# A change to a kernel

A Trainium2 kernel in raw Bass for eight cores. Each change is traced through the code before it is run; then its result is given, and at the end why.

## The inputs

From the reference program:

~~~python
D_MODEL = 1024
BATCH = 8
SEQ = 2048
DEPTH = 2
DEC_BATCH = 128
DEC_SEQ = 1
CHUNK = 128
D_A = D_MODEL
GMLP_HEADS = 4
GMLP_HEAD_DIM = D_A // GMLP_HEADS
D_B = D_MODEL
SSM_GROUP = 16
SSM_GROUPS = D_B // SSM_GROUP
SSM_STATE = 64
D_FF = 4 * D_MODEL
N_IN = 2 * D_A + D_B + 2 * D_MODEL
EPS = 1e-6
def setup_inputs(seed: int = 0) -> dict:
    key = jax.random.key(seed)
    ks = jax.random.split(key, 32)
    f32 = jnp.float32
    nrm = lambda k, shape, s: jax.random.normal(k, shape, f32) * s
    lam_im = jnp.tile(math.pi * jnp.arange(SSM_STATE, dtype=f32)[None, None, :], (DEPTH, SSM_GROUPS, 1))
    return {
        "x_prompt": nrm(ks[0], (BATCH, SEQ, D_MODEL), 1.0),
        "x_sample": nrm(ks[1], (DEC_BATCH, DEC_SEQ, D_MODEL), 1.0),
        "c_prompt": nrm(ks[2], (BATCH, D_MODEL), 1.0),
        "c_sample": nrm(ks[3], (DEC_BATCH, D_MODEL), 1.0),
        "state_ssm_re": nrm(ks[4], (DEPTH, DEC_BATCH, SSM_GROUPS, SSM_STATE), 0.5),
        "state_ssm_im": nrm(ks[5], (DEPTH, DEC_BATCH, SSM_GROUPS, SSM_STATE), 0.5),
        "w_ada": nrm(ks[6], (DEPTH, D_MODEL, 6 * D_MODEL), 0.5 * D_MODEL ** -0.5),
        "b_ada": nrm(ks[7], (DEPTH, 6 * D_MODEL), 0.01),
        "g_norm1": 1.0 + nrm(ks[8], (DEPTH, D_MODEL), 0.05),
        "g_norm2": 1.0 + nrm(ks[9], (DEPTH, D_MODEL), 0.05),
        "w_in": nrm(ks[10], (DEPTH, D_MODEL, N_IN), D_MODEL ** -0.5),
        "g_v": 1.0 + nrm(ks[11], (DEPTH, D_A), 0.05),
        "w_spatial": nrm(ks[12], (DEPTH, GMLP_HEADS, CHUNK, CHUNK), CHUNK ** -0.5),
        "b_spatial": 1.0 + nrm(ks[13], (DEPTH, GMLP_HEADS, CHUNK), 0.1),
        "lam_re": -0.5 * jnp.exp(nrm(ks[14], (DEPTH, SSM_GROUPS, SSM_STATE), 0.05)),
        "lam_im": lam_im,
        "log_dt": jax.random.uniform(ks[15], (DEPTH, SSM_GROUPS), f32, math.log(1e-3), math.log(1e-1)),
        "b_re": nrm(ks[16], (DEPTH, SSM_GROUPS, SSM_STATE, SSM_GROUP), (2 * SSM_GROUP) ** -0.5),
        "b_im": nrm(ks[17], (DEPTH, SSM_GROUPS, SSM_STATE, SSM_GROUP), (2 * SSM_GROUP) ** -0.5),
        "c_re": nrm(ks[18], (DEPTH, SSM_GROUPS, SSM_GROUP, SSM_STATE), (2 * SSM_STATE) ** -0.5),
        "c_im": nrm(ks[19], (DEPTH, SSM_GROUPS, SSM_GROUP, SSM_STATE), (2 * SSM_STATE) ** -0.5),
        "d_skip": nrm(ks[20], (DEPTH, D_B), 1.0),
        "w_glu": nrm(ks[21], (DEPTH, D_B, D_B), D_B ** -0.5),
        "b_glu": nrm(ks[22], (DEPTH, D_B), 0.01),
        "w_out": nrm(ks[23], (DEPTH, D_MODEL, D_MODEL), D_MODEL ** -0.5),
        "w_ff1": nrm(ks[24], (DEPTH, D_MODEL, D_FF), D_MODEL ** -0.5),
        "w_ff2": nrm(ks[25], (DEPTH, D_FF, D_MODEL), D_FF ** -0.5),
        "g_final": 1.0 + nrm(ks[26], (D_MODEL,), 0.05),
    }
~~~

## The kernel

This version passes the check below. Parts that the changes do not touch are left out, as marked.

~~~python
import numpy as np
import contextlib
import concourse.bass as bass
import concourse.mybir as mybir
from concourse.bass_utils import run_bass_kernel_spmd
F32 = mybir.dt.float32
BF16 = mybir.dt.bfloat16
I32 = mybir.dt.int32
AF = mybir.ActivationFunctionType
ALU = mybir.AluOpType
D = 1024
NT = 2064
TT = [(0, 416), (416, 416), (832, 416), (1248, 416), (1664, 400)]
TU = [(0, 512), (512, 512), (1024, 512), (1536, 512), (2048, 16)]
UP = [0, 1, 2, 3, 4]
DOWN = [4, 3, 2, 1, 0]
DEPTH = 2
# ... lines 18 to 22 left out
        self.sem = sem
        self.n = 0
        self.seen = seen
        self.now = {}
    def one(self, key=None):
        self.n += 1
        self.now[key] = self.n
        return 1
    def dma(self, key=None):
        self.n += 16
        self.now[key] = self.n
        return 16
    def at(self, key):
        return self.seen[key] if self.seen else 1
# ... lines 37 to 40 left out
    def wait_ge(self, sig, value):
        if value > self.met.get(sig, 0):
            self.h.wait_ge(sig.sem, value)
            self.met[sig] = value
# ... lines 45 to 50 left out
    def take(self, e, sig, key):
        b = self.n % 8
        self.n += 1
        if self.user[b] is not None:
            old, k = self.user[b]
            e.wait_ge(old, old.at(k))
        self.user[b] = (sig, key)
        self.holding[key] = self.tiles[b]
        return self.tiles[b]
def advance(steps, n):
    for _ in range(n):
        next(steps, None)
# ... lines 63 to 88 left out
def build_once(seen):
# ... lines 90 to 113 left out
    Bre_d = din("Bre", [DEPTH, 128, 512])
    Bim_d = din("Bim", [DEPTH, 128, 512])
    Cre_d = din("Cre", [DEPTH, 128, 512])
    Cim_d = din("Cim", [DEPTH, 128, 512])
# ... lines 118 to 127 left out
    tc_d = dscratch("tctab", [DEPTH, 8, 128, 2560], BF16)
# ... lines 129 to 131 left out
    x32 = sb("x32", [128, 8 * NT], F32)
    hb = sb("hb", [128, 8 * NT], BF16)
    bA = sb("bA", [128, 8 * NT], BF16)
    bB = sb("bB", [128, 8 * NT], BF16)
    wts = sb("wts", [128, NWS, 8, 512], BF16)
    arena = sb("arena", [128, 2048], F32)
    aux = sb("aux", [128, 2080], F32)
    tb = sb("tb", [128, 4, 512], BF16)
# ... lines 140 to 143 left out
    epsb = sb("epsb", [128, 1], F32)
# ... lines 145 to 156 left out
    pst = [st.enter_context(nc.psum_tensor("ps%d" % i, [128, 512], F32)) for i in range(8)]
    nrm = [aux[:, 416 * i:416 * i + 416] for i in range(2)]
# ... lines 159 to 165 left out
    Hst = x32[:, 8256:16448].bitcast(BF16).rearrange("p (g r a i w) -> p g r a i w", g=32, r=2, a=4, i=32)
# ... lines 167 to 173 left out
    h0b = hb[:, 0:1024].rearrange("p (g r t) -> p g r t", g=32, r=2)
    vs_bf = arena[0:16, 1536:2048].bitcast(BF16)
    E = [arena[:, 256 * i:256 * i + 256] for i in range(8)]
    Ec = [arena[:, 0:1024].rearrange("p (k i n) -> p i k n", k=4, i=4)[:, i, :, :] for i in range(4)]
# ... lines 178 to 187 stand in the diff
        sigs[name] = Sig(st.enter_context(nc.semaphore(name)), seen.setdefault(name, {}))
        return sigs[name]
    mm_done = sig("mm_done")
    act_done = sig("act_done")
    dve_done = sig("dve_done")
# ... lines 193 to 201 left out
    sin_ld = sig("sin_ld")
    cin_ld = sig("cin_ld")
    tab_st = [sig("tab_st%d" % i) for i in range(4)]
# ... lines 205 to 214 left out
    banks = Banks(pst)
    pst_of = banks.holding
# ... lines 217 to 219 left out
        t0, tn = TT[ti]
# ... lines 221 to 229 left out
    AR, AI, CR, CI, A8R, A8I, ABR, ABI = (s5c[:, i, :] for i in range(8))
    LAST = {"S": 4, "V": 16, "U": 4, "GA": 4, "GB": 4, "GLU": 4, "OUT": 0, "fu0": 0}
    def half_units(name):
        return [(m, ti) for half in range(2) for ti in UP for m in range(4 * half, 4 * half + 4)]
    def wsrc(key):
# ... lines 235 to 238 left out
        if name in ("U", "V", "S", "GA", "GB"):
            base = {"U": 0, "V": 1024, "S": 2048, "GA": 3072, "GB": 4096}[name]
# ... lines 241 to 259 left out
    def _(h):
# ... lines 261 to 273 left out
        def ada(l, b):
# ... lines 275 to 277 left out
            bank = banks.take(e, dve_done, ("mod", l, b))
# ... lines 279 to 282 left out
            ins.then_inc(mm_done.sem, mm_done.one(("mod", l, b)))
        def stat(N, ti):
            t0, tn = TT[ti]
            bank = banks.take(e, act_done, ("rms", N, ti))
# ... lines 287 to 291 left out
            ins.then_inc(mm_done.sem, mm_done.one(("st", N, ti)))
# ... lines 293 to 295 left out
                e.wait_ge(dve_done, dve_done.at(("hs", N)))
        def s_tile(l, slots, ti, m0=0, m1=8):
# ... lines 298 to 304 stand in the diff
            hb_ready(("n2", l), ti)
            for m in range(8):
                bank = banks.take(e, act_done, ("fu0", l, m, ti))
                project(bank, slots[m // 4], m % 4, hb, t0, tn, ("fu0", l, m, ti))
        def out_tile(l, slots, ti):
            t0, tn = TT[ti]
            e.wait_ge(dve_done, dve_done.at(("GLU", l, 7, ti)))
            for m in range(8):
                bank = banks.take(e, dve_done, ("OUT", l, m, ti))
                project(bank, slots[m // 4], m % 4, bB, t0, tn, ("OUT", l, m, ti))
        def fd3_tile(l, slots, ti):
            t0, tn = TT[ti]
            e.wait_ge(dve_done, dve_done.at(("fu3", l, 7, ti)))
            for m in range(8):
                bank = banks.take(e, dve_done, ("fd3", l, m, ti))
# ... lines 320 to 358 left out
        def states(l):
            if l:
                e.wait_ge(gw_ld, gw_ld.at(l))
# ... lines 362 to 368 stand in the diff
                bq = [banks.take(e, act_done if q % 2 == 0 else dve_done, ("Q", l, k, q)) for q in range(4)]
                for j in range(8):
                    for ri in range(2):
                        for q in range(4):
# ... lines 373 to 376 left out
                            if j == 7 and ri == 1:
                                ins.then_inc(mm_done.sem, mm_done.one(("Q", l, k, q)))
            bq = [banks.take(e, dve_done, ("ssm", l, q)) for q in range(4)]
            for k in range(8):
                for ri in range(2):
                    for q in range(4):
# ... lines 383 to 385 left out
                        if k == 7 and ri == 1:
                            ins.then_inc(mm_done.sem, mm_done.one(("ssm", l, q)))
        def v_half(l, cb):
            s = weights(("V", l, cb))
            for i in range(17):
                rows = 128 if i < 16 else 16
                bank = banks.take(e, act_done, ("V", l, cb, i))
# ... lines 393 to 396 left out
        def mix(l, m, ti):
            t0, tn = TU[ti]
            hh = m // 2
            bank = banks.take(e, dve_done, ("mix", l, m, ti))
# ... lines 401 to 409 left out
            ins.then_inc(mm_done.sem, mm_done.one(("mix", l, m, ti)))
        def u_half(l, half):
            s = weights(("U", l, half))
            units = [(m, ti) for ti in UP for m in range(4 * half, 4 * half + 4)]
            for n in range(len(units) + 2):
                if n < len(units):
                    m, ti = units[n]
                    t0, tn = TU[ti]
                    bank = banks.take(e, act_done, ("U", l, m, ti))
# ... lines 419 to 421 left out
        def gate_half(l, name, half):
            s = weights((name, l, half))
            for ti in UP:
                t0, tn = TT[ti]
                for m in range(4 * half, 4 * half + 4):
                    bank = banks.take(e, act_done, (name, l, m, ti))
# ... lines 428 to 432 left out
        def kernel_of(l, k):
            s = weights(("tc", l, k))
            W, Bb = tc_view(s)
            bank = banks.take(e, act_done, ("zs", l, k - 1)) if k else banks.take(e, dve_done, ("ktd", l, 0))
# ... lines 437 to 441 left out
            ins.then_inc(mm_done.sem, mm_done.one(("kt", l, k)))
            kt_bank[l, k] = bank
            return s
        def s5_out(l, s0):
            s = s0
            for k in range(8):
# ... lines 448 to 457 left out
                for b in range(4):
                    for tau in range(2 * b + 2):
                        lo = max(tau, 2 * b)
# ... lines 461 to 467 stand in the diff
                            for q in range(4):
                                p = slice(32 * q, 32 * q + 32)
                                ins = h.matmul(yb[b][p, 256 * i2:256 * i2 + 256], lhsT=W[:, 2 * b + i2 + 1, q, ri, :],
                                               rhs=Hst[:, 4 * k + q, ri, :, :, :].rearrange("p a i w -> p a w i"),
                                               start=False, stop=False, skip_group_check=True, tile_position=(0, 32 * q))
                    ins.then_inc(mm_done.sem, mm_done.one(("y", l, k, b)))
# ... lines 474 to 484 left out
                ins.then_inc(mm_done.sem, mm_done.one(("y", l, k, 4)))
                s = s_next
        def glu_half(l, half):
            s = weights(("GLU", l, half))
            for ti in UP:
                t0, tn = TT[ti]
                for m in range(4 * half, 4 * half + 4):
                    e.wait_ge(act_done, act_done.at(("zs", l, 7)))
                    bank = banks.take(e, act_done, ("GLU", l, m, ti))
                    project(bank, s, m % 4, bA, t0, tn, ("GLU", l, m, ti))
        def up_half(l, name, half):
            s = weights((name, l, half))
            for ti in UP:
                t0, tn = TT[ti]
                for m in range(4 * half, 4 * half + 4):
                    bank = banks.take(e, act_done, (name, l, m, ti))
                    project(bank, s, m % 4, hb, t0, tn, (name, l, m, ti))
        def down_half(l, name, half):
            s = weights((name, l, half))
            g = int(name[2])
            for ti in UP:
                t0, tn = TT[ti]
                e.wait_ge(dve_done, dve_done.at(("fu%d" % g, l, 7, 0 if g == 0 else ti)))
                for m in range(4 * half, 4 * half + 4):
                    bank = banks.take(e, dve_done, (name, l, m, ti))
# ... lines 510 to 540 left out
    def coef_act(e, h, l):
# ... lines 542 to 544 left out
        h.activation(out=sml(2), in_=sml(2), func=AF.Exp).then_inc(act_done.sem, act_done.one(("dt", l)))
        e.wait_ge(dve_done, dve_done.at(("lr", l)))
        h.activation(out=sml(5), in_=sml(3), func=AF.Exp).then_inc(act_done.sem, act_done.one(("er", l)))
        e.wait_ge(dve_done, dve_done.at(("ang", l)))
        h.activation(out=arena[:, 96 * 8:96 * 10], in_=arena[:, 96 * 8:96 * 10], func=AF.Sin, scale=6.28318).then_inc(
            act_done.sem, act_done.one(("sin", l)))
        e.wait_ge(dve_done, dve_done.at(("coef", l)))
        for i in range(4):
            h.dma_start(out=ac_d[l, :, i, :], in_=sml(12 + i)[0:64, 32:96]).then_inc(ac_st.sem, ac_st.dma(l))
# ... lines 554 to 562 stand in the diff
                G = (E0[5], E0[6])
            else:
                e.wait_ge(dve_done, dve_done.at(("wc", 0, 1, tau)))
                G = (E0[2], E0[3]) if tau % 2 == 0 else (E0[0], E0[1])
            for g2 in range(2):
                for ri in range(2):
                    expand(h, v[:, :, :, ri, 16 * g2:16 * g2 + 16], G[ri], g2 + (2 if ri == 1 and tau >= 0 else 0)).then_inc(
# ... lines 570 to 577 stand in the diff
            e.wait_ge(dve_done, dve_done.at(("gw", 0, 1, tau)))
            G = (Ec0[6], Ec0[7]) if tau % 2 == 0 else (Ec0[2], Ec0[3])
            for g2 in range(2):
                for ri in range(2):
                    expand(h, GW[:, :, tau, ri, 64 * g2:64 * g2 + 64], G[ri], 4 + g2).then_inc(act_done.sem, act_done.one(("gw", 0, 1, tau)))
            yield
    def gen_act(e, h, l):
        n_out = [0]
        def stage_slot():
            i = n_out[0] % 2
            n_out[0] += 1
# ... lines 589 to 595 stand in the diff
        yield
        for part, hf in (("s", 0), ("c", 0), ("c", 1), ("s", 1)):
            cols = slice(256 * hf, 256 * hf + 256)
            if part == "s":
                if hf == 0:
                    e.wait_ge(ac_st, ac_st.at(l))
                    e.wait_ge(dve_done, dve_done.at(("powers", l)))
                else:
                    e.wait_ge(dve_done, dve_done.at(("gw", l, 1, 7)))
                    e.wait_ge(act_done, act_done.at(("gw", l, 1, 7)))
                for i, src in enumerate((Bre_d, Bim_d, Cre_d, Cim_d)):
                    h.dma_start(out=E[i], in_=src[l, :, cols]).then_inc(sin_ld.sem, sin_ld.dma((l, hf)))
                for tau in range(-1, 9):
                    i, slot = stage_slot()
                    v = slot.rearrange("p (g r m) -> p g r m", g=16, r=2)
                    if tau < 0:
                        e.wait_ge(dve_done, dve_done.at(("bb", l, hf)))
                        G = (E[5], E[6])
                    else:
                        e.wait_ge(sin_ld, sin_ld.at((l, hf)))
                        e.wait_ge(dve_done, dve_done.at(("wc", l, hf, tau)))
# ... lines 617 to 621 left out
                            ins.then_inc(act_done.sem, act_done.one(("wc", l, hf, tau)))
                    e.wait_ge(act_done, act_done.at(("wc", l, hf, tau)))
                    base = 2304 if tau < 0 else 256 * tau
# ... lines 625 to 627 left out
            else:
# ... lines 629 to 634 left out
                for g in range(8):
                    src = ac_d[l:l + 1, 8 * g + 4 * hf:8 * g + 4 * hf + 4, :, :].rearrange("o k i n -> o (k i n)")
# ... lines 637 to 639 left out
                for tau in range(8):
                    e.wait_ge(dve_done, dve_done.at(("gw", l, hf, tau)))
                    G = (Ec[6], Ec[7]) if tau % 2 == 0 else (Ec[2], Ec[3])
                    i, slot = stage_slot()
# ... lines 644 to 646 left out
                            expand(h, v[:, :, ri, 64 * g2:64 * g2 + 64], G[ri], 4 + g2).then_inc(act_done.sem, act_done.one(("gw", l, hf, tau)))
                    e.wait_ge(act_done, act_done.at(("gw", l, hf, tau)))
                    h.dma_start(out=gw_d[4 * hf:4 * hf + 4, :, 256 * tau:256 * tau + 256].rearrange("k p n -> p k n"),
                                in_=slot.rearrange("p (k n) -> p k n", k=4)).then_inc(tab_st[i].sem, tab_st[i].dma("gw"))
                    yield
    def gen_dve(e, h, l, parts):
        def sml(i):
            return arena[:, 96 * i:96 * i + 96]
        def last():
            e.wait_ge(dve_done, dve_done.n)
        def tt(out, in0, in1, op, key=None):
            h.tensor_tensor(out=out, in0=in0, in1=in1, op=op).then_inc(dve_done.sem, dve_done.one(key))
# ... lines 659 to 668 left out
        def cmul(o_re, o_im, s_re, s_im, f_re, f_im, t1, t2, key):
            tt(o_im, s_re, f_im, ALU.mult)
            tt(o_re, s_im, f_re, ALU.mult)
            n = dve_done.n
            tt(t1, s_re, f_re, ALU.mult)
            tt(t2, s_im, f_im, ALU.mult)
            e.wait_ge(dve_done, n)
            tt(o_im, o_im, o_re, ALU.add)
            last()
            tt(o_re, t1, t2, ALU.subtract, key)
        def coefficients():
# ... lines 680 to 726 left out
            h.tensor_copy(out=A8R, in_=a_r[:, 0:32]).then_inc(dve_done.sem, dve_done.one())
            h.tensor_copy(out=A8I, in_=a_i[:, 0:32]).then_inc(dve_done.sem, dve_done.one())
# ... lines 729 to 731 left out
            h.tensor_copy(out=ABR, in_=A8R).then_inc(dve_done.sem, dve_done.one())
            h.tensor_copy(out=ABI, in_=A8I).then_inc(dve_done.sem, dve_done.one())
# ... lines 734 to 736 left out
        for part, hf in parts:
# ... lines 738 to 740 left out
            elif part == "s":
                if l:
                    v = [x.rearrange("p (g h) -> p g h", g=16) for x in E]
                    f = [s5c[:, i, 16 * hf:16 * hf + 16].unsqueeze(2).to_broadcast([128, 16, 16]) for i in range(4)]
                else:
                    v = E0
# ... lines 747 to 753 stand in the diff
                for tau in range(1, 9):
                    (sr, si), (o_r, o_i) = ((v[2], v[3]), (v[0], v[1])) if tau % 2 else ((v[0], v[1]), (v[2], v[3]))
                    e.wait_ge(act_done, act_done.at(("wc", l, hf, tau - 2)))
                    last()
                    cmul(o_r, o_i, sr, si, f[0], f[1], v[4], v[7], ("wc", l, hf, tau))
                    yield
            else:
                e.wait_ge(cin_ld, cin_ld.at((l, hf)))
# ... lines 762 to 764 left out
                a_re, a_im, c_re, c_im, b_re, b_im, g_re, g_im = Ec if l else Ec0
# ... lines 766 to 783 left out
    def _(h):
# ... lines 785 to 787 left out
        def own(key):
            e.wait_ge(act_done, act_done.at(key))
# ... lines 790 to 796 left out
        def done(ins, key):
            ins.then_inc(act_done.sem, act_done.one(key))
# ... lines 799 to 801 left out
        def norm_squares(N, order, j):
            ti = order[j]
            t0, tn = TT[ti]
# ... lines 805 to 812 stand in the diff
                else:
                    name, l = ("OUT", N[1]) if N[0] == "n2" else ("fd3", N[1] - 1)
                    e.wait_ge(dve_done, dve_done.at(("x", name, l, 4) if ti == 4 else (name, l, k, ti)))
                done(h.activation(out=bufk(hb, k, t0, tn), in_=xt(ti)[:, k, :], func=AF.Square), ("sq", N, ti, k))
        def norm_root(N, order, j):
            ti = order[j]
            t0, tn = TT[ti]
            e.wait_ge(mm_done, mm_done.at(("st", N, ti)))
            if j >= 2:
                e.wait_ge(dve_done, dve_done.at(("nd", N, order[j - 2])))
# ... lines 823 to 829 stand in the diff
            sh, sc = (0, 8) if N[0] == "n1" else (24, 32)
            hc = hcols(ti)
            for k in range(8):
                e.wait_ge(dve_done, dve_done.at(("xr", N, ti, k)))
                done(h.activation(out=bufk(hb, k, t0, hc), in_=tmp[(8 * j + k) % 3][:, 0:hc], func=AF.Identity, scale=mod[:, sc + k, 0:1],
# ... lines 835 to 844 stand in the diff
            t0, tn = TT[ti]
            e.wait_ge(mm_done, mm_done.at((name, l, m, ti)))
            slot = tb_slot((name, l, m, ti))
            done(h.activation(out=slot[:, 0:tn], in_=pst_of[name, l, m, ti][:, 0:tn], func=AF.Relu), (name, l, m, ti))
# ... lines 849 to 851 left out
        def states(l):
# ... lines 853 to 855 left out
            e.wait_ge(dve_done, dve_done.at(("nd", ("n1", l), 4)))
            for k in range(8):
                for q in (0, 2):
                    e.wait_ge(mm_done, mm_done.at(("Q", l, k, q)))
                    done(h.activation(out=states_of(k, q), in_=pst_of["Q", l, k, q][:].rearrange("p (r w i) -> p r w i", w=2, i=32), func=AF.Copy),
                         ("Q", l, k, q))
        def v_square(l, cb, i):
            rows = 128 if i < 16 else 16
            src = vtm[:, 1024 * i + 512 * cb:1024 * i + 512 * cb + 512] if i < 16 else vs32[:, 512 * cb:512 * cb + 512]
# ... lines 865 to 870 stand in the diff
                    e.wait_ge(mm_done, mm_done.at(("V", l, cb, i)))
                    p = pst_of["V", l, cb, i]
                    c = slice(512 * cb, 512 * cb + 512)
                    if i < 16:
                        if i == 8 and cb == 0:
                            e.wait_ge(ss_st, ss_st.at(l))
                        done(h.activation(out=vtm[:, 1024 * i + 512 * cb:1024 * i + 512 * cb + 512], in_=p[:, :], func=AF.Gelu_apprx_tanh),
                             ("vg", l, cb, i))
                    else:
                        e.wait_ge(dve_done, dve_done.at(("wc", l, 1, 8)))
                        done(h.activation(out=vs32[:, c], in_=p[0:16, :], func=AF.Gelu_apprx_tanh), ("vg", l, cb, i))
                        done(h.activation(out=vs_bf[:, c], in_=p[0:16, :], func=AF.Gelu_apprx_tanh), ("vgb", l, cb))
                    act_done.now["V", l, cb, i] = act_done.n
                    if before:
                        v_square(l, *before)
# ... lines 886 to 889 left out
        def scaled_matrices(l, half, ti):
            e.wait_ge(dve_done, dve_done.at(("WI", l)))
            e.wait_ge(dve_done, dve_done.at(("nd", ("n1", l), 4)))
            for C in range(4 * ti, 4 * ti + 4):
                if half:
                    e.wait_ge(mm_done, mm_done.at(("mix", l, 3, ti)))
                done(h.activation(out=wsR[:, C, :, :], in_=wsm[:, 2 * half:2 * half + 2, :], func=AF.Identity, scale=vrs[:, C:C + 1]),
                     ("wsR", l, half, C))
        def u_stage(l):
            for half in range(2):
                scaled_matrices(l, half, 0)
                for ti in UP:
                    if ti < 3:
                        scaled_matrices(l, half, ti + 1)
                    t0, tn = TU[ti]
                    for m in range(4 * half, 4 * half + 4):
# ... lines 906 to 919 stand in the diff
        def kernel_evac(l, k):
            e.wait_ge(mm_done, mm_done.at(("kt", l, k)))
            e.wait_ge(pool_done, pool_done.at(("zero", l)))
            for q in range(4):
                p = slice(32 * q, 32 * q + 32)
                done(h.activation(out=KTx[p, k % 4, 1:8, 32 * q:32 * q + 32], in_=kt_bank[l, k][p, 32:256].rearrange("p (t m) -> p t m", t=7),
# ... lines 926 to 932 stand in the diff
                    done(h.activation(out=place(k, 2 * b, 2), in_=pst_of["z", l, k, b][:].rearrange("p (i b c) -> p i b c", i=2, b=16),
                                      func=AF.Gelu_apprx_tanh), ("z", l, k, b))
                e.wait_ge(mm_done, mm_done.at(("y", l, k, 4)))
                done(h.activation(out=bA[:, k * NT + 2048:k * NT + 2064], in_=pst_of["zs", l, k][:, 256:272], func=AF.Gelu_apprx_tanh),
                     ("zs", l, k))
        def glu_stage(l):
            for m, ti in half_units("GLU"):
                t0, tn = TT[ti]
                e.wait_ge(mm_done, mm_done.at(("GLU", l, m, ti)))
                slot = tb_slot(("GLU", l, m, ti))
                done(h.activation(out=slot[:, 0:tn], in_=pst_of["GLU", l, m, ti][:, 0:tn], func=AF.Sigmoid,
                                  bias=vec_sb[:, l, 72 + m:73 + m]), ("GLU", l, m, ti))
        def between(N, order, after):
# ... lines 946 to 953 left out
            norm_b(N, order, 4)
# ... lines 955 to 962 stand in the diff
        done(h.activation(out=cs_bf[:], in_=c_sb, func=AF.Silu), "cs")
        coef_act(e, h, 0)
        N = ("n1", 0)
        norm_a(N, UP, 0)
        e.wait_ge(const_ld, const_ld.at("all"))
        for_states, for_features = first_act_s(e, h), first_act_c(e, h)
        advance(for_states, 3)
        advance(for_features, 6)
        norm_b(N, UP, 0)
        advance(for_features, 2)
# ... lines 973 to 984 stand in the diff
            u_stage(l)
            ga_stage(l)
# ... lines 987 to 992 stand in the diff
            gen = gen_act(e, h, l + 1) if l + 1 < DEPTH else iter(())
            n = 0
            for name in FFN[1:7]:
                for m, ti in half_units(name):
# ... lines 997 to 1008 left out
    def _(h):
        e = Eng(h)
        def last():
            e.wait_ge(dve_done, dve_done.n)
        def own(key):
            e.wait_ge(dve_done, dve_done.at(key))
        def done(ins, key=None):
            ins.then_inc(dve_done.sem, dve_done.one(key))
        def tt(out, in0, in1, op, key=None):
            done(h.tensor_tensor(out=out, in0=in0, in1=in1, op=op), key)
        def modulation(l, b):
            m0 = 4 * b
            e.wait_ge(mm_done, mm_done.at(("mod", l, b)))
            tt(mod[:, m0:m0 + 4, :], pst_of["mod", l, b][:, 0:68].rearrange("p (m n) -> p m n", n=17),
               vec_sb[:, l, m0:m0 + 4].unsqueeze(2).to_broadcast([128, 4, 17]), ALU.add, ("mod", l, b))
            if b in (2, 3, 8, 9):
                g0 = 48 + m0 - 8 if b < 4 else 56 + m0 - 32
                last()
                done(h.scalar_tensor_tensor(out=mod[:, m0:m0 + 4, :], in0=mod[:, m0:m0 + 4, :], scalar=1.0,
                                            in1=vec_sb[:, l, g0:g0 + 4].unsqueeze(2).to_broadcast([128, 4, 17]), op0=ALU.add, op1=ALU.mult),
                     ("scale", l, b))
        def norm(N, order, j):
# ... lines 1031 to 1048 stand in the diff
                last()
                tt(smp[:], xt(4)[:, :, 384:400], r[:, 384:400].unsqueeze(1).to_broadcast([128, 8, 16]), ALU.mult)
# ... lines 1051 to 1055 left out
        def resid_unit(name, l, gate, m, ti):
# ... lines 1057 to 1059 left out
            e.wait_ge(mm_done, mm_done.at((name, l, m, ti)))
# ... lines 1061 to 1067 left out
        def resid_tile(name, l, gate, ti):
# ... lines 1069 to 1071 left out
                resid_unit(name, l, gate, m, ti)
            if ti == 4:
# ... lines 1074 to 1083 stand in the diff
            for i in range(5):
                if l:
                    e.wait_ge(xs_st[i], xs_st[i].at(l - 1))
            for k in range(8):
                for q in (1, 3):
                    e.wait_ge(mm_done, mm_done.at(("Q", l, k, q)))
                    done(h.tensor_copy(out=states_of(k, q), in_=pst_of["Q", l, k, q][:].rearrange("p (r w i) -> p r w i", w=2, i=32)), ("Q", l, k, q))
        def sample_states(l):
            e.wait_ge(pool_done, pool_done.at(("hT", l)))
            v = lambda t: t.rearrange("p (k q n) -> p q k n", k=8, q=4)
            for q in range(4):
                e.wait_ge(mm_done, mm_done.at(("ssm", l, q)))
                tt(v(Ssm)[:, q], pst_of["ssm", l, q][:, 0:256].rearrange("p (k n) -> p k n", k=8), v(h0f)[:, q], ALU.add, ("ssm", l, q))
        def scan(l):
            v = lambda i: arena[:, 512 * i:512 * i + 512].rearrange("p (g r b) -> p g r b", g=32, r=2)
            Hs, T13, T24 = v(0), v(1), v(2)
            Qb = [Hst[:, :, :, :, i, :] for i in range(32)]
# ... lines 1101 to 1106 stand in the diff
            for i in range(1, 32):
                last()
                tt(T13, Hs, bc(A8R, 8), ALU.mult)
                yield
# ... lines 1111 to 1125 left out
            for b in range(1, 8):
# ... lines 1127 to 1137 left out
                tt(Cc[:, :, 1, :], Ta[:, :, 1, :], Tb[:, :, 0, :], ALU.add)
                yield
            if l:
                e.wait_ge(sp_st, sp_st.at(l - 1))
# ... lines 1142 to 1165 stand in the diff
            tt(wsm[:], wsm[:], tmask[:].unsqueeze(1).to_broadcast([128, 4, 128]), ALU.mult, ("wsm", l))
        def v_finish(l):
            e.wait_ge(act_done, act_done.at(("vq", l, 1, 16)))
            tt(vrs[:], vss[:, 0, :], vss[:, 1, :], ALU.add)
# ... lines 1170 to 1179 left out
        def u_mixed(l, m, ti):
# ... lines 1181 to 1183 left out
            e.wait_ge(mm_done, mm_done.at(("mix", l, m, ti)))
# ... lines 1185 to 1277 left out
        N = ("n1", 0)
        advance(gen_dve(e, h, 0, [("a", 0)]), 1)
        for_states, for_features = gen_dve(e, h, 0, [("s", 1)]), gen_dve(e, h, 0, [("c", 1)])
# ... lines 1281 to 1284 left out
            modulation(0, b)
        norm(N, UP, 0)
# ... lines 1287 to 1294 stand in the diff
            def mod_due():
                if later:
                    modulation(l, later.pop(0))
            mask_matrices(l)
            states(l)
            sample_states(l)
# ... lines 1301 to 1307 stand in the diff
            mod_due()
            u_half(l, 1, chain)
            mod_due()
            ga_half(l, 0, chain)
# ... lines 1312 to 1343 left out
    def _(h):
        e = Eng(h)
        def tt(out, in0, in1, op, key=None):
            e.wait_ge(pool_done, pool_done.n)
            h.tensor_tensor(out=out, in0=in0, in1=in1, op=op).then_inc(pool_done.sem, pool_done.one(key))
# ... lines 1349 to 1366 left out
                cast_ld.sem, cast_ld.dma(("bias", l)))
        def advanced_samples(l):
            v = lambda t: t.rearrange("p (g r t) -> p g r t", g=32, r=2)
            bc = lambda f: f.unsqueeze(2).unsqueeze(3).to_broadcast([128, 32, 2, 16])
# ... lines 1371 to 1394 left out
    def _(h):
# ... lines 1396 to 1400 left out
        h.dma_start(out=c_sb, in_=cT.rearrange("(k p) n -> p k n", p=128)).then_inc(cs_ld.sem, cs_ld.dma("cs"))
        h.dma_start(out=xt(0), in_=cols(xT3, 0)).then_inc(x_ld[0].sem, x_ld[0].dma("first"))
        for o, i in ((vec_sb[:], vecs.rearrange("l p n -> p l n")), (msk[:], msk_d), (ident[:], ident_d), (gfin_sb[:], gfin)):
            h.dma_start(out=o, in_=i).then_inc(const_ld.sem, const_ld.dma("all"))
        e.wait_ge(ac_st, ac_st.at(0))
        e.wait_ge(dve_done, dve_done.at(("powers", 0)))
        for g in range(8):
            src = ac_d[0:1, 8 * g:8 * g + 8, :, :].rearrange("o k i n -> o (k i n)")
            h.dma_start(out=arena[16 * g:16 * g + 16, :], in_=src.to_broadcast([16, 2048])).then_inc(car_ld.sem, car_ld.dma(0))
        e.wait_ge(w_ld[2], w_ld[2].at(("ada", 0, 2)))
        h.dma_start(out=xt(1), in_=cols(xT3, 1)).then_inc(x_ld[1].sem, x_ld[1].dma("first"))
        e.wait_ge(w_ld[0], w_ld[0].at(("ada", 0, 3)))
# ... lines 1413 to 1420 stand in the diff
            if l:
                e.wait_ge(mm_done, mm_done.at(("fd3", l - 1, 7, 4)))
                for i in range(2):
                    e.wait_ge(tab_st[i], tab_st[i].at("gw"))
                h.dma_start(out=GW.rearrange("p k t r m -> p k (t r m)"), in_=gw_d.rearrange("k p n -> p k n")).then_inc(gw_ld.sem, gw_ld.dma(l))
                e.wait_ge(act_done, act_done.at(("wsR", l - 1, 1, 15)))
            h.dma_start(out=wsm[:], in_=wsT[l].rearrange("h s t -> s h t")).then_inc(ws_ld.sem, ws_ld.dma(l))
            e.wait_ge(dve_done, dve_done.at(("nd", ("n1", l), 4)))
# ... lines 1429 to 1431 left out
            h.dma_start(out=h0f, in_=h0_d[l]).then_inc(h0_ld.sem, h0_ld.dma(l))
            e.wait_ge(mm_done, mm_done.at(("ssm", l, 3)))
            h.dma_start(out=gv16, in_=gvb[l]).then_inc(gv_ld.sem, gv_ld.dma(l))
            e.wait_ge(dve_done, dve_done.at(("ssm", l, 3)))
            h.dma_start(out=ss_o[l], in_=Ssm).then_inc(ss_st.sem, ss_st.dma(l))
            e.wait_ge(dve_done, dve_done.at(("vs32", l)))
            h.dma_start(out=gv_o[l], in_=vs32).then_inc(gv_st.sem, gv_st.dma(l))
            e.wait_ge(dve_done, dve_done.at(("chn", l)))
            h.dma_start(out=sp_o[l], in_=chn[:]).then_inc(sp_st.sem, sp_st.dma(l))
            src = xs3 if l else xT3
            e.wait_ge(mm_done, mm_done.at(("y", l, 7, 4)))
# ... lines 1443 to 1451 left out
        for ti in UP:
# ... lines 1453 to 1487 left out
    state = lambda a: a.reshape(DEPTH, 32, 2, 64).transpose(0, 2, 3, 1).reshape(DEPTH, 128, 32)
# ... lines 1489 to 1516 left out
        m.update(xT=xT, cT=cT, h0=h0)
# ... lines 1518 to 1538 left out
~~~

## The check

Each version is built for the chip and then run in the instruction-level simulator with its race detector on. The run must end, and the outputs must be finite and agree with the reference within bounds. A version can fail by a data race, a semaphore race, a deadlock, NaN or inf, wrong values, a read of memory that it has not written, or a refusal by the build. The simulator fills memory that was never written with NaN and refuses most reads of bytes that still belong to an earlier tile. The race detector takes semaphore waits and drains, with what follows from them, as order. Queue order serves between TensorE's matmuls and transposes, except in the row-tile case below; on another engine it does not order a compute instruction's write after an earlier compute instruction's read, whatever the distance. It also counts as data races, when nothing orders them, two engines on one PSUM bank and 32-partition quadrant, reads included; two matmuls from different row tiles of one tiling mode into one bank and quadrant; and two Pool instructions in which different Q7 cores both read or both write the same 16 partitions, the cores being counted from each operand's start partition. A wait on an engine's compute instruction covers its earlier compute instructions. Most reads of SBUF or PSUM bytes last written under another tensor's name are refused, padding included.

## Change 1, to the kernel above

~~~diff
--- before.py
+++ after.py
@@ -178,10 +178,12 @@
     Ec += [t.rearrange("p (k n) -> p k n", k=4) for t in E[4:]]
     late_x = [x32[:, 13312 + 512 * i:13824 + 512 * i].rearrange("p (k n) -> p k n", k=8) for i in range(6)]
     late_h = [hb[:].bitcast(F32).rearrange("p (k n) -> p k n", k=8)[:, :, 624 + 64 * i:688 + 64 * i] for i in range(2)]
-    late_h4 = [hb[:].bitcast(F32).rearrange("p (k n) -> p k n", k=8)[:, :, 832 + 64 * i:896 + 64 * i] for i in range(3)]
-    late_a4 = bA[:].bitcast(F32).rearrange("p (k n) -> p k n", k=8)[:, :, 896:960]
-    late_slot = [bA[:].rearrange("p (k n) -> p k n", k=8)[:, :, 1248 + 256 * i:1504 + 256 * i] for i in range(2)]
-    E0 = [t.rearrange("p k (q h) -> p k q h", q=4) for t in late_x[0:4] + late_h4 + [late_a4]]
+    late_a = [bA[:].bitcast(F32).rearrange("p (k n) -> p k n", k=8)[:, :, 624 + 64 * i:688 + 64 * i] for i in range(6)]
+    in_tb = [tb[:, 2 * i:2 * i + 2, :].rearrange("p a n -> p (a n)").bitcast(F32).rearrange("p (k n) -> p k n", k=8) for i in range(2)]
+    B0 = [t.rearrange("p k (q h) -> p k q h", q=4) for t in late_x[0:2]]
+    E0 = [t.rearrange("p k (q h) -> p k q h", q=4) for t in late_a[0:2] + in_tb + late_a[2:6]]
+    slot_x = [x32[:, 13312 + 1024 * i:14336 + 1024 * i].bitcast(BF16).rearrange("p (k n) -> p k n", k=8) for i in range(2)]
+    slot_arena = [arena[:, 1024 * i:1024 * i + 1024].bitcast(BF16).rearrange("p (k n) -> p k n", k=8) for i in range(2)]
     Ec0 = [arena[:].rearrange("p (k i n) -> p i k n", k=8, i=4)[:, i, :, :] for i in range(4)] + late_x[4:6] + late_h
     sigs = {}
     def sig(name):
@@ -298,7 +300,7 @@
             t0, tn = TT[ti]
             hb_ready(("n1", l), ti)
             for m in range(m0, m1):
-                bank = banks.take(e, dve_done if l == 0 and m % 2 else act_done, ("S", l, m, ti))
+                bank = banks.take(e, act_done if l else dve_done, ("S", l, m, ti))
                 project(bank, slots[m // 4], m % 4, hb, t0, tn, ("S", l, m, ti))
         def fu0_tile(l, slots, ti):
             t0, tn = TT[ti]
@@ -362,7 +364,7 @@
             else:
                 e.wait_ge(act_done, act_done.at(("gw", 0, 1, 7)))
             for k in range(8):
-                if l == 0 and k % 2:
+                if l == 0:
                     e.wait_ge(dve_done, dve_done.at(("S", l, k, 4)))
                 else:
                     e.wait_ge(act_done, act_done.at(("S", l, k, 4)))
@@ -461,7 +463,7 @@
                         n = 2 * b + 2 - lo
                         h.matmul(yb[b][:, 256 * (lo - 2 * b):512].rearrange("p (i b c) -> p i b c", i=n, b=16), lhsT=KTx[:, k % 4, tau, :],
                                  rhs=place(k, lo - tau, n), start=(tau == 0), stop=(tau == 0), skip_group_check=(tau > 0))
-                e.wait_ge(dve_done, dve_done.at(("chain", l)))
+                e.wait_ge(act_done, act_done.at(("state", l, 31)))
                 for b in range(4):
                     for i2 in range(2):
                         for ri in range(2):
@@ -554,9 +556,13 @@
     def first_act_s(e, h):
         for tau in range(-1, 9):
             i = (tau + 1) % 2
-            v = late_slot[i].rearrange("p k (q r m) -> p k q r m", q=4, r=2)
+            slot = slot_x[i] if tau < 2 else slot_arena[i]
+            v = slot.rearrange("p k (q r m) -> p k q r m", q=4, r=2)
             if tau > 0:
                 e.wait_ge(tab_st[i], tab_st[i].n)
+            if tau == 2:
+                e.wait_ge(dve_done, dve_done.at(("gw", 0, 1, 7)))
+                e.wait_ge(act_done, act_done.at(("gw", 0, 1, 7)))
             e.wait_ge(sin_ld, sin_ld.at((0, 1)))
             if tau < 0:
                 e.wait_ge(dve_done, dve_done.at(("bb", 0, 1)))
@@ -570,8 +576,10 @@
                         act_done.sem, act_done.one(("wc", 0, 1, tau)))
             e.wait_ge(act_done, act_done.at(("wc", 0, 1, tau)))
             base = 2304 if tau < 0 else 256 * tau
-            h.dma_start(out=tc_d[0, :, :, base:base + 256].rearrange("k p n -> p k n"), in_=late_slot[i]).then_inc(
+            h.dma_start(out=tc_d[0, :, :, base:base + 256].rearrange("k p n -> p k n"), in_=slot).then_inc(
                 tab_st[i].sem, tab_st[i].dma(("tc", 0)))
+            if tau < 2:
+                tab_st[i].now["x"] = tab_st[i].n
             yield
     def first_act_c(e, h):
         for tau in range(8):
@@ -589,7 +597,8 @@
             if n_out[0] > 2:
                 e.wait_ge(tab_st[i], tab_st[i].n)
             return i, aux_b[:, 1024 * i:1024 * i + 1024]
-        e.wait_ge(dve_done, dve_done.at(("chain", l - 1)))
+        e.wait_ge(dve_done, dve_done.at(("state", l - 1, 31)))
+        e.wait_ge(act_done, act_done.at(("state", l - 1, 31)))
         e.wait_ge(mm_done, mm_done.at(("fu0", l - 1, 7, 0)))
         h.dma_start(out=arena[:, 0:288], in_=lam_d[l]).then_inc(lam_ld.sem, lam_ld.dma(l))
         coef_act(e, h, l)
@@ -747,7 +756,8 @@
                     f = [s5c[:, i, :].rearrange("p (k q) -> p k q", q=4).unsqueeze(3).to_broadcast([128, 8, 4, 16]) for i in range(4)]
                 e.wait_ge(sin_ld, sin_ld.at((l, hf)))
                 last()
-                cmul(v[5], v[6], v[0], v[1], f[2], f[3], v[4], v[7], ("bb", l, hf))
+                b_re, b_im = v[0:2] if l else B0
+                cmul(v[5], v[6], b_re, b_im, f[2], f[3], v[4], v[7], ("bb", l, hf))
                 dve_done.now["wc", l, hf, 0] = dve_done.n
                 yield
                 yield
@@ -805,8 +815,6 @@
             if N == ("n1", 0) and ti == 3:
                 own(("gw", 0, 1, 7))
                 e.wait_ge(dve_done, dve_done.at(("gw", 0, 1, 7)))
-            if N == ("n1", 0) and ti == 4:
-                own(("wc", 0, 1, 8))
             for k in range(8):
                 if N == ("n1", 0):
                     e.wait_ge(x_ld[ti], x_ld[ti].at("first"))
@@ -823,7 +831,9 @@
             if j == 0 and N[0] == "n1" and N[1]:
                 for i in range(2):
                     e.wait_ge(tab_st[i], tab_st[i].at(("tc", 1)))
-            done(h.activation(out=nrm[j % 2][:, 0:tn], in_=pst_of["rms", N, ti][:, 0:tn], func=AF.Sqrt, bias=epsb[:, 0:1]), ("rms", N, ti))
+            done(h.activation(out=nrm[j % 2][:, 0:tn], in_=pst_of["rms", N, ti][:, 0:tn], func=AF.Ln, bias=epsb[:, 0:1]), ("rms", N, ti))
+            own(("rms", N, ti))
+            done(h.activation(out=nrm[j % 2][:, 0:tn], in_=nrm[j % 2][:, 0:tn], func=AF.Exp, scale=-0.5), ("rstd", N, ti))
         def norm_b(N, order, j):
             ti = order[j]
             t0, tn = TT[ti]
@@ -835,10 +845,7 @@
                                   bias=mod[:, sh + k, 0:1]), ("h", N, ti, k))
         def s_evac(l, ti):
             t0, tn = TT[ti]
-            if l == 0 and ti >= 3:
-                for i in range(2):
-                    e.wait_ge(tab_st[i], tab_st[i].at(("tc", 0)))
-            for m in range(0, 8, 1 if l else 2):
+            for m in range(8):
                 e.wait_ge(mm_done, mm_done.at(("S", l, m, ti)))
                 done(h.activation(out=bufk(bA, m, t0, tn), in_=pst_of["S", l, m, ti][:, 0:tn], func=AF.Copy), ("S", l, m, ti))
         def up_evac(name, l, m, ti):
@@ -865,6 +872,9 @@
             own(("vg", l, cb, i))
             done(h.activation(out=tb[0:rows, (17 * cb + i) % 4, :], in_=src, func=AF.Square, accum_out=vss[0:rows, cb, i:i + 1]), ("vq", l, cb, i))
         def v_stage(l):
+            if l == 0:
+                own(("wc", 0, 1, 8))
+                e.wait_ge(dve_done, dve_done.at(("wc", 0, 1, 8)))
             before = None
             for cb in range(2):
                 for i in range(17):
@@ -906,14 +916,23 @@
                         e.wait_ge(mm_done, mm_done.at(("U", l, m, ti)))
                         slot = tb_slot(("U", l, m, ti))
                         done(h.activation(out=slot[:, 0:tn], in_=pst_of["U", l, m, ti][:, 0:tn], func=AF.Gelu_apprx_tanh), ("U", l, m, ti))
+        def state_copy(l, i):
+            now = arena[:, 0:512] if i % 2 == 0 else arena[:, 1536:2048]
+            e.wait_ge(dve_done, dve_done.at(("taken", l, i) if i < 31 else ("state", l, 31)))
+            done(h.activation(out=Hst[:, :, :, :, i, :].rearrange("p g r a w -> p (g r a) w"), in_=now.rearrange("p (n w) -> p n w", w=2), func=AF.Copy),
+                 ("state", l, i))
         def ga_stage(l):
-            for m, ti in half_units("GA"):
+            for n, (m, ti) in enumerate(half_units("GA")):
+                if n >= 9 and n % 4 == 1:
+                    state_copy(l, (n - 9) // 4)
                 t0, tn = TT[ti]
                 e.wait_ge(mm_done, mm_done.at(("GA", l, m, ti)))
                 slot = tb_slot(("GA", l, m, ti))
                 done(h.activation(out=slot[:, 0:tn], in_=pst_of["GA", l, m, ti][:, 0:tn], func=AF.Sigmoid), ("GA", l, m, ti))
         def gb_half(l, half):
-            for m, ti in half_units("GB")[20 * half:20 * half + 20]:
+            for n, (m, ti) in enumerate(half_units("GB")[20 * half:20 * half + 20]):
+                if n % 2 == 0:
+                    state_copy(l, 8 + 10 * half + n // 2)
                 t0, tn = TT[ti]
                 e.wait_ge(mm_done, mm_done.at(("GB", l, m, ti)))
                 done(h.activation(out=bufk(sgb, m, t0, tn), in_=pst_of["GB", l, m, ti][:, 0:tn], func=AF.Sigmoid), ("GB", l, m, ti))
@@ -926,7 +945,7 @@
                                   func=AF.Copy), ("kt", l, k))
         def s5_out(l):
             for k in range(8):
-                if k < 7:
+                if 0 < k < 7:
                     kernel_evac(l, k + 1)
                 e.wait_ge(mm_done, mm_done.at(("y", l, k, 3)))
                 for b in range(4):
@@ -955,8 +974,8 @@
             for ti in order[1:]:
                 after(ti)
         h.dma_start(out=arena[:, 0:288], in_=lam_d[0]).then_inc(lam_ld.sem, lam_ld.dma(0))
-        for i, src in enumerate((Bre_d, Bim_d, Cre_d, Cim_d)):
-            h.dma_start(out=late_x[i].rearrange("p k n -> p (k n)"), in_=src[0]).then_inc(sin_ld.sem, sin_ld.dma((0, 1)))
+        for to, src in ((late_x[0], Bre_d), (late_x[1], Bim_d), (in_tb[0], Cre_d), (in_tb[1], Cim_d)):
+            h.dma_start(out=to.rearrange("p k n -> p (k n)"), in_=src[0]).then_inc(sin_ld.sem, sin_ld.dma((0, 1)))
         for i, src in enumerate((Brc_d, Bic_d)):
             h.dma_start(out=late_x[4 + i].rearrange("p k n -> p (k n)"), in_=src[0]).then_inc(cin_ld.sem, cin_ld.dma((0, 1)))
         e.wait_ge(cs_ld, cs_ld.at("cs"))
@@ -973,12 +992,10 @@
         norm_squares(N, UP, 1)
         for j in range(1, 5):
             norm_root(N, UP, j)
+            norm_b(N, UP, j)
             if j < 4:
                 norm_squares(N, UP, j + 1)
-            norm_b(N, UP, j)
-            s_evac(0, j - 1)
-            advance(for_states, (0, 3, 4, 0, 0)[j])
-        s_evac(0, 4)
+                advance(for_states, (0, 2, 3, 2)[j])
         for l in range(DEPTH):
             states(l)
             v_stage(l)
@@ -987,6 +1004,9 @@
             gb_half(l, 0)
             kernel_evac(l, 0)
             gb_half(l, 1)
+            kernel_evac(l, 1)
+            for i in range(28, 32):
+                state_copy(l, i)
             s5_out(l)
             glu_stage(l)
             between(("n2", l), DOWN, lambda ti, l=l: fu0_evac(l, ti))
@@ -1031,18 +1051,15 @@
             ti = order[j]
             t0, tn = TT[ti]
             r = nrm[j % 2][:, 0:tn]
-            e.wait_ge(act_done, act_done.at(("rms", N, ti)))
-            done(h.reciprocal(out=r, in_=r), ("rstd", N, ti))
+            e.wait_ge(act_done, act_done.at(("rstd", N, ti)))
             for k in range(8):
                 n = 8 * j + k
                 if N[0] == "fin":
-                    own(("rstd", N, ti))
                     done(h.scalar_tensor_tensor(out=xt(ti)[:, k, :], in0=xt(ti)[:, k, :], scalar=gfin_sb[:, k:k + 1], in1=r,
                                                 op0=ALU.mult, op1=ALU.mult), ("yo", ti))
                     continue
                 if n >= 3:
                     e.wait_ge(act_done, act_done.at(("h", N, order[(n - 3) // 8], (n - 3) % 8)))
-                own(("rstd", N, ti))
                 tt(tmp[n % 3][:, 0:tn], xt(ti)[:, k, :], r, ALU.mult, ("xr", N, ti, k))
             if N[0] != "fin" and ti == 4:
                 sh, sc = (0, 8) if N[0] == "n1" else (24, 32)
@@ -1074,10 +1091,12 @@
                 resid_samples(name, l, 0, 8)
         def s_evac(ti):
             t0, tn = TT[ti]
-            if ti >= 3:
-                for i in range(2):
-                    e.wait_ge(tab_st[i], tab_st[i].at(("tc", 0)))
-            for m in range(1, 8, 2):
+            if ti == 0:
+                own(("gw", 0, 1, 7))
+            if ti == 3:
+                own(("wc", 0, 1, 8))
+                e.wait_ge(act_done, act_done.at(("wc", 0, 1, 8)))
+            for m in range(8):
                 e.wait_ge(mm_done, mm_done.at(("S", 0, m, ti)))
                 done(h.tensor_copy(out=bufk(bA, m, t0, tn), in_=pst_of["S", 0, m, ti][:, 0:tn]), ("S", 0, m, ti))
         def states(l):
@@ -1101,6 +1120,8 @@
             pair = lambda t: t.rearrange("p g r (a w) -> p g r a w", w=2)
             bc = lambda f, n: f.unsqueeze(2).unsqueeze(3).to_broadcast([128, 32, 2, n])
             e.wait_ge(act_done, act_done.at(("Q", l, 7, 2)))
+            for i in range(2):
+                e.wait_ge(tab_st[i], tab_st[i].at(("tc", l)))
             last()
             done(h.tensor_copy(out=pair(Hs), in_=Qb[0]))
             yield
@@ -1142,24 +1163,25 @@
             last()
             done(h.tensor_copy(out=chn[:].rearrange("p (g r o) -> p g r o", g=32, r=2), in_=Cc), ("chn", l))
             yield
-            for i in range(32):
-                if i < 31:
-                    last()
-                    tt(T13, Hs, bc(A8R, 8), ALU.mult)
-                    yield
-                    tt(T24, Hs, bc(A8I, 8), ALU.mult)
-                    yield
-                    last()
-                    tt(pair(T13), Qb[i], pair(T13), ALU.add)
-                    yield
-                last()
-                done(h.tensor_copy(out=Qb[i], in_=pair(Hs)), ("chain", l))
+            H2 = (Hs, v(3))
+            for i in range(31):
+                now, then = H2[i % 2], H2[(i + 1) % 2]
+                last()
+                tt(T13, now, bc(A8R, 8), ALU.mult)
                 yield
-                if i < 31:
-                    last()
-                    tt(Hs[:, :, 0, :], T13[:, :, 0, :], T24[:, :, 1, :], ALU.subtract)
-                    tt(Hs[:, :, 1, :], T13[:, :, 1, :], T24[:, :, 0, :], ALU.add)
-                    yield
+                tt(T24, now, bc(A8I, 8), ALU.mult)
+                yield
+                last()
+                tt(pair(T13), Qb[i], pair(T13), ALU.add, ("taken", l, i))
+                yield
+                if i:
+                    e.wait_ge(act_done, act_done.at(("state", l, i - 1)))
+                else:
+                    e.wait_ge(mm_done, mm_done.at(("mix", l, 7, 4)))
+                last()
+                tt(then[:, :, 0, :], T13[:, :, 0, :], T24[:, :, 1, :], ALU.subtract)
+                tt(then[:, :, 1, :], T13[:, :, 1, :], T24[:, :, 0, :], ALU.add, ("state", l, i + 1))
+                yield
         def mask_matrices(l):
             e.wait_ge(ws_ld, ws_ld.at(l))
             e.wait_ge(cast_ld, cast_ld.at("mask"))
@@ -1287,8 +1309,9 @@
         advance(for_features, 2)
         for ti in range(1, 5):
             norm(N, UP, ti)
+            advance(for_states, (0, 1, 1, 2, 0)[ti])
             s_evac(ti - 1)
-            advance(for_states, (0, 3, 4, 0, 0)[ti])
+            advance(for_states, (0, 1, 2, 0, 0)[ti])
         s_evac(4)
         for l in range(DEPTH):
             later = list(range(4, 12)) if l == 0 else [10, 11]
@@ -1301,7 +1324,7 @@
             chain = scan(l)
             advance(chain, 50)
             mod_due()
-            advance(chain, 50)
+            advance(chain, 46)
             mod_due()
             v_finish(l)
             u_half(l, 0, chain)
@@ -1413,8 +1436,8 @@
         h.dma_start(out=xt(2), in_=cols(xT3, 2)).then_inc(x_ld[2].sem, x_ld[2].dma("first"))
         e.wait_ge(w_ld[1], w_ld[1].at(("S", 0, 0)))
         h.dma_start(out=xt(3), in_=cols(xT3, 3)).then_inc(x_ld[3].sem, x_ld[3].dma("first"))
-        e.wait_ge(dve_done, dve_done.at(("wc", 0, 1, 8)))
-        e.wait_ge(act_done, act_done.at(("wc", 0, 1, 8)))
+        for i in range(2):
+            e.wait_ge(tab_st[i], tab_st[i].at("x"))
         e.wait_ge(dve_done, dve_done.at(("gw", 0, 1, 7)))
         h.dma_start(out=xt(4), in_=cols(xT3, 4)).then_inc(x_ld[4].sem, x_ld[4].dma("first"))
         for l in range(DEPTH):
~~~

### Trace

1. Hunks in order.
   - Aliases: `late_a` (bA), `in_tb` (tb), `B0`, `slot_x` (x32), `slot_arena` (arena); E0 is recomposed.
   - PE: layer-0 S banks are released by `dve_done`, `states` waits follow, and the "chain" wait becomes act `("state", l, 31)`.
   - `first_act_s`: new slots, new wait at tau 2, key "x".
   - `gen_act`: two state waits replace "chain".
   - `gen_dve`: bb reads B0.
   - ACT norm: one wait dropped at tile 4; Sqrt becomes Ln and Exp.
   - ACT `s_evac`: tab_st waits dropped, all eight m.
   - `v_stage`: wc 8 waits added for l 0.
   - `state_copy` added in GA, GB and before `s5_out`; `kernel_evac(l, 1)` moved earlier.
   - Input loads: C goes to tb. Main ACT loop is reordered.
   - DVE norm: reciprocal dropped. DVE `s_evac`: tab_st waits replaced by wc 8 waits, all m.
   - `scan`: tab_st wait, two alternating state buffers.
   - DVE advances; 50 becomes 46; SP waits for "x" before xt(4).

2. Alias ranges. `late_a` has float columns 624 to 1008 per k, so bf16 columns 1248 to 2016: bA tiles 3 and 4. DVE `s_evac` at ti 3 waits `own(("wc", 0, 1, 8))` and the act key, which covers the cmul chain and every expand reading it. `in_tb` is 1024 bf16, that is 512 floats or 8 by 64, per pair of tb slots. Its first printed later writer, `v_square`, follows the new waits at the head of `v_stage`. These close.

3. Does `slot_x[0]` (x32 13312 to 14336, equal to B0) get overwritten while bb reads it? At tau -1 ACT waits `("bb", 0, 1)`, the last subtract, and cmul has already waited for all four products. Slot 1 (14336 to 15360) has no input any more. tau 1 waits tab_st[0] at 16. Closed by the bb wait.

4. The load of xt(4). "x" is 32 on tab_st[0] (tau -1, 1) and 16 on tab_st[1] (tau 0). tau 3 waits for 32 and tau 2 waits for 16 before the next store is issued, so no mixed increments meet those values. `late_x[4:6]` is covered by the dve gw 7 wait. The load is ordered.

5. Counting advances. ACT makes 3 + 2 + 3 + 2 = 10 trips, tau -1 to 8. DVE adds 1+1, 1+2, 2 = 7; the old total was also 7. Before tile 3's `s_evac`, DVE has emitted wc 8 if the unprinted initial advances (lines 1281 to 1284) gave three, as the old totals imply. ACT at j=1 wants wc 2 and 3; wc 3 follows `s_evac(0)`, whose hb tile 0 was written earlier. At j=2, wc 5 and 6 follow `s_evac(1)`, whose tile was written at j=1. No cycle appears in the printed lines.

6. Norm arithmetic. Ln(x + eps), then Exp(-0.5 ·), gives the reciprocal root. `own(("rms", N, ti))` orders the in-place pass, and DVE waits on act "rstd". Both operands are legal on ScalarE. tile 4's dropped `own` protected `late_h4`, which is gone from hb. Good.

7. `scan` with two buffers. i=0 goes from Hs to v(3) after `mm_done.at(("mix", l, 7, 4))`; i=1 goes from v(3) to Hs after act state 0; i=30 goes from Hs to v(3) as state 31. `state_copy` reads arena 0:512 for even i and 1536:2048 for odd i, so 31 reads v(3). "taken" puts the Qb[i] read before the Hst overwrite. Copies: GA n = 9, 13, …, 37 gives 0 to 7; GB gives 8 to 17 and 18 to 27; then 28 to 31. All 32 occur once. How the hidden DVE stages advance the chain against these waits is not printed, so no deadlock is claimed.

8. `kernel_evac(l, 1)` now precedes the copies 28 to 31; PE issues kt 1 in the left-out part of `s5_out`, and the printed wait for state 31 comes after the intra-block matmuls. Nothing printed closes a cycle.

9. The arena slots. `slot_arena[0]` is columns 0:1024 and `slot_arena[1]` is 1024:2048, on all partitions. tau 2, 4, 6, 8 use slot 1. Each trip waits for the previous store from its own slot, so tau 8 waits for tau 6's. The tau 8 store itself,
   `h.dma_start(out=tc_d[...], in_=slot).then_inc(tab_st[i].sem, ...)`,
   is left reading columns 1024:2048, and tau 7's is left reading 0:1024. Which later arena writers wait for them?

10. DVE: `scan` waits `tab_st[i].at(("tc", l))` for both slots before writing Hs, T13, T24. That closes 0:1536 and, later, v(3).

11. ACT: `vs_bf = arena[0:16, 1536:2048]` lies inside slot 1. `v_stage(0)`, at cb 0, i 16, does
   `done(h.activation(out=vs_bf[:, c], in_=p[0:16, :], ...), ("vgb", l, cb))`,
   with c = 0:512, so float columns 1536:1792 of partitions 0 to 15. Those bytes are a source of the tau 8 store. Waits in front of it: `own(("wc", 0, 1, 8))`, dve wc 8, mm V, ss_st at i 8, `v_square`'s `own(("vg", l, cb, i))` for the earlier i, dve wc 8 again. act wc 8 marks the expand that filled the slot, not the store reading it. The ACT queue issued that store, but the Trainium skill's DMA page says only the full completion count on its semaphore shows a DMA has finished; issuing it gives nothing.

12. Does another wait imply it? The old ACT and DVE `s_evac` waits on tab_st `("tc", 0)` are removed. ACT's tab_st wait in `norm_root` holds only for layer 1. ss_st follows dve `("ssm", l, 3)`, emitted before `scan` begins. PE `states` waits on act gw and dve S, neither following the store. tc weights are consumed after V.

13. One route remains: a V bank whose old user is `("mod", 0, 4)`, since DVE emits that after 50 chain steps and so after the tab_st wait. It would need the ada matmuls placed before the first V half; PE's main loop (lines 510 to 540) is left out. DVE has two `mod_due()` calls ahead of `v_finish`, which would also suit an ada after each V half, where cb 0, i 16 is not reached by that wait. The printed lines give no ordering for cb 0.

14. Weighing: the aliases, x32 reuse, norm and state copies hold where printed; chain pacing is unseen. The fault met first is ACT's `vs_bf` write against the unfinished tau 8 store from the same arena bytes: a write after a DMA read with no completion wait shown. It does not need unlucky timing, as the detector judges order. The forecast is a data race, with a hidden bank wait as the remaining doubt.

Verdict before the run: it fails with a data race (chance of passing: 24 in 100).

### Result

The version failed with a data race.

~~~text
RaceCondition: Single-core race (core 0)
WRITE(sb_arena) without proper synchronization with prior op READ(sb_arena) that updates tab_st1 to 80, but this WRITE only waited on tab_st1 >= 64. The prior op is SDMA packets on HWDGE queue of Activation (qActDynamicHW) engines 0,1,2,3,4,5,6,7,8,9,10,11,12,13,14,15 (#20 on engine 0).
Prior Instruction I-15537 : ACT DMACopy out=[dt.bfloat16@tctab_set+2048:[[2560, 128], [327680, 8], [1, 256]]] in=[dt.bfloat16@sb_arena_set+2048:[[4096, 128], [256, 8], [1, 256]]] queue=qActDynamicHW mode=Copy oob_is_err=True cce_op=AluOpType.bypass single_packet=False ant_dge_precooked=True  update:S[tab_st1]+=16
Current Instruction I-15656 : ACT Activation out=[dt.bfloat16@sb_arena_set+3072:[[4096, 16], [1, 512]]] in=[dt.float32@ps5_set:[[512, 16], [1, 512]], 0, 1, 0] func=ActivationFunctionType.Gelu_apprx_tanh  update:S[act_done]++1
~~~

## Trying a fix

Step 11 found it: the prior read is the tau 8 store from `slot_arena[1]`, the fifth on `tab_st1`, hence 80. ACT had waited only for 64 (tau 6) when it wrote `vs_bf` at bf16 column 3072. `v_stage` must wait for `("tc", 0)` on both slots' semaphores.

~~~diff
--- before.py
+++ after.py
@@ -876,4 +876,6 @@
                 own(("wc", 0, 1, 8))
                 e.wait_ge(dve_done, dve_done.at(("wc", 0, 1, 8)))
+                for i in range(2):
+                    e.wait_ge(tab_st[i], tab_st[i].at(("tc", 0)))
             before = None
             for cb in range(2):
~~~

Both last stores, tau 7 and tau 8, must land before any V evacuation of layer 0, so `vs_bf` is written after the reads. ACT issued both stores earlier in its own stream, and later increments on these semaphores come only from `gen_act` on the same engine, after the wait: no cycle or mixed count arises. The remaining risk is a second fault behind the first, in the pacing of `scan` against `state_copy`, which is partly unprinted. Chance of passing: 80 in 100.

The patched version passed the check.

The run confirms the cause and that the printed wait closes it; the patched version was not run on a chip. The patch cures the fault but orders more than needed. "`v_stage` must wait for `("tc", 0)` on both slots' semaphores" is too strong: `slot_arena[0]` ends at column 1024, so `tab_st[1]` alone covers `vs_bf`. Placed at the stage's head, the wait also holds the 16 evacuations into `vtm` that come before the first write of `vs_bf`. That later increments come only from `gen_act` leaned on left-out lines.

## Why change 1 failed

A compute write over bytes that a DMA issued by ACT or SP reads has to be ordered after a wait that shows that DMA complete, such as one for its full completion count. Before the change the staging slots lay in bA, and both `s_evac` functions waited for `tab_st[i].at(("tc", 0))` before reusing them; `vs_bf` shared no bytes with a staging slot. The change moved slot 1 onto the bytes of `vs_bf` and dropped those waits from both functions, and the one it added in `scan` holds DVE, not ACT. A chip is exposed too: by the Trainium skill's DMA page, issue from the same engine is no completion. No chip run shows the damage.

The trace in hindsight. Step 11 decided it; steps 9 and 12 lead there.

Steps 5, 7, 8 and 13 leaned on left-out lines. The result settles step 13's doubt: no hidden bank wait ordered this write after the store. The pass of the patched version settles the unseen chain pacing for the simulator only.

To carry over. When a staging slot for DMA stores issued by ACT or SP moves into a shared buffer, list every later writer of those bytes and check that each compute writer is ordered after a wait that shows the store complete, such as one for its full completion count, by its own engine or through another, and not only after the instruction that filled the slot.
